# A change to a kernel

A Trainium2 kernel in raw Bass. Each change is traced through the code before it is run; then its result is given, and at the end why.

## The inputs

From the reference program:

~~~python
D_MODEL = 1024
BATCH = 1
SEQ = 512
DEPTH = 2
GRID_W = 64
Q_BLOCK = 128
ROPE_THETA = 10000.0
EPS = 1e-6
GQA_HEADS = 8
GQA_KV_HEADS = 2
GQA_GROUP = GQA_HEADS // GQA_KV_HEADS
GQA_HEAD_DIM = 64
GQA_WIDTH = GQA_HEADS * GQA_HEAD_DIM
GQA_KV_WIDTH = GQA_KV_HEADS * GQA_HEAD_DIM
MLA_HEADS = 8
MLA_Q_RANK = 256
MLA_KV_RANK = 128
MLA_NOPE_DIM = 64
MLA_ROPE_DIM = 32
MLA_V_DIM = 64
MLA_QK_DIM = MLA_NOPE_DIM + MLA_ROPE_DIM
MLA_WIDTH = MLA_HEADS * MLA_V_DIM
MIX_WIDTH = GQA_WIDTH + MLA_WIDTH
IN_SIZES = (GQA_WIDTH, GQA_KV_WIDTH, GQA_KV_WIDTH, MLA_Q_RANK, MLA_KV_RANK + MLA_ROPE_DIM)
IN_WIDTH = sum(IN_SIZES)
IN_OFFSETS = tuple(int(v) for v in np.cumsum(IN_SIZES)[:-1])
MEM_TOKENS = 256
MEM_HEADS = 4
MEM_HEAD_DIM = 128
MEM_WIDTH = MEM_HEADS * MEM_HEAD_DIM
N_EXPERTS = 16
EXPERT_FF = 512
EC_CAPACITY_FACTOR = 2
CTX_LEN = 256
N_GROUPS = 4
GROUP_W = D_MODEL // N_GROUPS
HEAD_DIM = 64
N_HEADS = GROUP_W // HEAD_DIM
NA_WIN_ROWS = 8
NA_WIN_COLS = 16
def setup_inputs(seed=0):
    out = dict(first_inputs(seed))
    for name, value in second_inputs(seed + 1).items():
        if name != "x":
            out[name + "_2"] = value
    return out
def setup_inputs(seed=0):
    import zlib
    import numpy as np
    out = dict(_drawn_inputs(seed))
    spreads = {}
    factors = {'gqa_q_norm': 3.982,
     'gqa_k_norm': 3.686,
     'mla_q_norm': 3.524,
     'out_norm_gqa': 2.927,
     'out_norm_mla': 3.155,
     'ln_mem': 8.0,
     'ln_mem_kv': 8.0,
     'ln_ffn': 3.695,
     'ln_final': 2.809,
     'norm1_g_2': 7.996,
     'norm2_g_2': 4.569,
     'na_rpb_2': 41.251,
     'sgu_ln_g_2': 8.0,
     'sgu_ln_b_2': 8.0,
     'sgu_b_2': 8.0,
     'diff_lq1_2': 8.0,
     'diff_lk1_2': 8.0,
     'diff_lq2_2': 8.0,
     'diff_lk2_2': 8.0,
     'diff_subln_g_2': 64.0,
     'final_g_2': 9.061}
    for name, (base, spread) in spreads.items():
        noise = np.random.default_rng([zlib.crc32(name.encode()), seed]).standard_normal(out[name].shape)
        drawn = base * np.exp(spread * noise) if base else spread * noise
        out[name] = __import__('jax').numpy.asarray(drawn.astype(out[name].dtype))
    for name, factor in factors.items():
        out[name] = (out[name] * factor).astype(out[name].dtype)
    return out
~~~

## The kernel

This version passes the check below. Parts that the changes do not touch are left out, as marked.

~~~python
import math
from contextlib import ExitStack
import numpy as np
import concourse.bass as bass
from concourse import mybir
from concourse.alu_op_type import AluOpType as ALU
F32 = mybir.dt.float32
F32R = mybir.dt.float32r
ACT = mybir.ActivationFunctionType
AX = mybir.AxisListType.X
ADD, MUL, SUB, MAX = ALU.add, ALU.mult, ALU.subtract, ALU.max
P = 128
D = 1024
KD = D // P
T = 512
TB = T // P
CT = 256
L = 2
# ... lines 19 to 29 left out
AHEAD = 3
# ... lines 31 to 104 left out
    feat = np.zeros((P, 2, P))
# ... lines 106 to 153 left out
    lead, (rows, cols) = a.shape[:-2], a.shape[-2:]
# ... lines 155 to 161 left out
ENGINES = ("tensor_step", "vector_step", "scalar_step", "pool_step")
class Steps:
    def __init__(self, known, sems):
        self.known, self.sems, self.at = known, sems, {}
    def put(self, key, value):
        assert key not in self.at, key
        self.at[key] = value
    def after(self, key):
        sem, value = self.known[key] if self.known is not None else ("tensor_step", 1)
        return self.sems[sem], value
class Done:
    def __init__(self, steps, name):
        self.steps, self.name, self.count = steps, name, 0
    def __call__(self, *keys):
        self.count += 1
        for key in keys:
# ... lines 178 to 187 left out
        self.steps, self.name, self.slots, self.n, self.owner, self.former = steps, name, slots, 0, {}, None
    def take(self, key):
        slot = self.n % len(self.slots)
        self.n += 1
        self.former = self.free(self.owner[slot]) if slot in self.owner else None
        self.owner[slot] = key
        self.steps.put(("slot", self.name, key), slot)
        return self.slots[slot]
# ... lines 196 to 211 left out
def build(nc, A, known):
    ctx = ExitStack()
    with ctx:
        def sem(name):
            return ctx.enter_context(nc.semaphore(name))
        tensor_step, vector_step, scalar_step, pool_step = (sem(n) for n in ENGINES)
        sems = dict(zip(ENGINES, (tensor_step, vector_step, scalar_step, pool_step)))
        st = Steps(known, sems)
        after = st.after
        NW = 8
        HI_SLOTS = (5, 6, 7)
# ... lines 223 to 235 left out
        X = sb("x", KD * T)[:, :].rearrange("p (k t) -> p k t", k=KD)
# ... lines 237 to 280 left out
        PO = Ring(st, "PO", banks[6:8])
# ... lines 282 to 322 left out
        for l in range(L):
            def conditioned(q, a, b):
                if l == 0:
                    for k in range(a, b):
                        ada_chunk(l, q, k)
            def cols(name, c):
                packed((name, l), "w_in_2", (l,), c // 256, KD, 256)
# ... lines 330 to 338 left out
            if l == 0:
                chunk(("feat", l), fo[:, o:o + 4 * CT + 256], 4 * CT + 256)
            else:
                chunk(("feat", l), fo[:, o + 4 * CT:o + 4 * CT + 256], 256)
# ... lines 343 to 359 stand in the diff
            outs(1)
            outs(3)
            for n, (kind, s, i) in enumerate(ff_chunks()):
# ... lines 363 to 372 left out
        load_order = [key for key, _, _ in chunks]
        WF = lambda key: ("free", "W", key)
        HIGH_SLOTS = (5, 6, 7)
        LOADED = [i for i in range(NW) if i not in HIGH_SLOTS]
# ... lines 377 to 396 stand in the diff
            if key[0] == "w_four":
                hi_former[key[1]] = [holder[z][1] for z in HI_SLOTS]
            if key[0] == "w_out" and key[2] == 1:
                for z in HI_SLOTS:
# ... lines 401 to 413 left out
        def parts_of(key):
            n = int(np.prod(dims_of[key]))
            return weight_parts_of[high_of[key]][:, 0:n], weight_parts_of[slot_of[key]][:, 0:n]
        used = []
# ... lines 418 to 424 left out
        def paired(c, tag, nk, p_slots, t_slots, spread=None):
# ... lines 426 to 478 left out
        for l in range(L):
# ... lines 480 to 508 left out
            alone = c.rounded(f"df_alone{l}", 4, 4, P)
# ... lines 510 to 523 left out
        def units(kind, l, pairs, blocks, heads=2):
# ... lines 525 to 531 left out
        def na_blocks(l):
# ... lines 533 to 539 stand in the diff
            return ("o" + u[0], u[1], u[2])
        block = ctx.enter_context(nc.Block())
        def small_sem(key):
            name = "load_" + "_".join(str(x) for x in key)
# ... lines 544 to 550 left out
        def _(eng):
            for i in range(4):
                eng.dma_start(X[:, 2 * i:2 * i + 2, :], A["x"].rearrange("(k p) t -> p k t", p=P)[:, 2 * i:2 * i + 2, :]).then_inc(small["xin", i], 16)
            for key, src, dims in chunks:
                if former_of[key]:
                    eng.wait_ge(*after(former_of[key]))
                w = weights[slot_of[key]]
                eng.dma_start(w[:, 0:int(np.prod(dims))] if len(src.shape) == 2 else as_dims(w, dims), src).then_inc(w_sem[slot_of[key]], 16)
        @block.tensor
        def _(eng):
# ... lines 561 to 576 stand in the diff
                    if PB.former:
                        eng.wait_ge(*after(PB.former))
# ... lines 579 to 584 stand in the diff
                            for t in range(len(keys)):
                                mm(o[t], lhs[t][k][part], rhs[k][0], k == 0 and not part, False)
                    for k in ks:
                        if needs_low:
                            eng.wait_ge(*after(needs_low[k]))
                        for t, key in enumerate(keys):
                            i = mm(o[t], lhs[t][k][0], rhs[k][1], False, k == end)
                            if k == end:
                                i.then_inc(*done(("out", key), *(frees[t] if frees else ())))
            def halves(parts, j, ks=range(KD)):
                return [(parts[0][:, k, P * j:P * j + P], parts[1][:, k, P * j:P * j + P]) for k in ks]
            def tile3(key, lhs, rhs, n=T, free=(), needs=()):
                o = PB.take(key)[:, 0:n]
                if PB.former:
                    eng.wait_ge(*after(PB.former))
                for k, ((ah, al), (bh, bl)) in enumerate(zip(lhs, rhs)):
                    if needs:
                        eng.wait_ge(*after(needs[k]))
                    mm(o, ah, bh, k == 0, False)
                    mm(o, ah, bl, False, False)
                    i = mm(o, al, bh, False, k == len(lhs) - 1)
                i.then_inc(*done(("out", key), *free))
# ... lines 607 to 690 left out
            def attend_blocks(pus, S, score, V, blocks, okey, nq, between=None, turn_lag=1, value_lag=2, late=False):
                for i in range(len(pus) + value_lag):
# ... lines 693 to 699 left out
                    if value_lag <= i:
                        pu = pus[i - value_lag]
                        us = heads_of(pu)
                        last = pu[3] == nq(pu) - 1
# ... lines 704 to 708 left out
            for l in range(L):
# ... lines 710 to 750 left out
                def gqa_score(pu):
                    _, _, j, q = pu
# ... lines 753 to 755 left out
                    high, low = S["H5R"], S["L5R"]
# ... lines 757 to 771 left out
                def mla_score(pu):
                    _, _, j, q = pu
# ... lines 774 to 776 left out
                        tile(("S", u), [S["QM"].get((l, h))[0:QK, q * P:q * P + P]], [S["KM"].get((l, h))[0:QK, :]],
                             free=(S["QM"].free((l, h)), S["KM"].free((l, h))) if q == TB - 1 else ())
# ... lines 779 to 827 left out
                def mem_score(pu):
                    _, _, j, q = pu
                    eng.wait_ge(*after(("mqc", l, j)))
                    eng.wait_ge(*after(("mkc", l, j)))
                    tile(("S", pu + (0,)), [S["QT"][:, j, q * P:q * P + P]], [S["KT"][:, j, :]], n=CT)
# ... lines 833 to 999 left out
            def ada(l, q, k, ring):
                if k == 0:
                    ring.take(("ada", l, q))
                    if ring.former:
                        eng.wait_ge(*after(ring.former))
                    eng.wait_ge(*after(("cs",)))
                o = ring.get(("ada", l, q))
                w = weight(("ada", l, q, k))
                for g in range(4):
                    i = mm(o[32 * g:32 * g + 2, :], CS[:, k, :], w[:, 512 * g:512 * g + 512], k == 0, k == KD - 1)
                i.then_inc(*done(WF(("ada", l, q, k)), *((("out", ("ada", l, q)),) if k == KD - 1 else ())))
# ... lines 1011 to 1023 left out
            for l in range(L):
                S = B["four", l]
                H = S["H"]
                if l == 0:
                    for k in range(KD):
                        ada(0, 0, k, PO)
                    ada_turn(0, 0, PB)
                else:
# ... lines 1032 to 1056 stand in the diff
                        wcur[0] = weight_parts(("w_out", l, g))
                        for key in [("y2", l, g, j, i) for j in range(2) for i in range(1 + both)]:
                            eng.wait_ge(*after(key))
                    w = wcur[0]
                    for m in ms:
                        end = (WF(("w_out", l, g)),) if m == KD - 1 else ()
                        tile3(("o2", l, g, m), halves(w, m, range(2)), YP[0], free=() if both else end)
                        if both:
# ... lines 1065 to 1078 stand in the diff
                nb = 6 if both else 4
                for c in range(nb):
# ... lines 1081 to 1089 left out
                if both:
                    norm_sums(("fin1",), S, range(KD), KD, "one1024")
                    wd = as_dims(wf, (4, CT))
                    for j in range(2):
                        tile(("fyc", l, j), [S["UV"][:, TB + c, j, P * i:P * i + P] for i in range(2) for c in range(2)],
                             [wd[:, 2 * i + c, :] for i in range(2) for c in range(2)], n=CT, free=(WF(("feat", l)),) if j else ())
                meet(("sgu", l))
# ... lines 1097 to 1109 stand in the diff
                for j in range(2):
                    for i0, cs in enumerate((range(TB), range(TB, nb))[:1 + both]):
# ... lines 1112 to 1117 left out
                                       S["VS"][:, c, 64 * (2 * j + g):64 * (2 * j + g) + 64], w[:, 2 * j + g, :])
                        i.then_inc(*done(("out", ("sg", l, j, i0)), *((WF(("w_s", l)),) if j == 1 and i0 == both else ())))
# ... lines 1120 to 1127 stand in the diff
                S = B["na", l]
                project_rows("nv", "w_nv", 6)
# ... lines 1130 to 1135 left out
                def na_score(pu):
                    kind, _, j, q = pu
# ... lines 1138 to 1160 left out
                def df_score(u, half):
                    kind, _, j, q, h = u
# ... lines 1163 to 1170 left out
                    alone = S["QZ"][z].get(u)
                    for n, (a, b) in enumerate(((0, "KH"), (0, "KL"), (1, "KH"))):
                        lhs = alone[:, a, :]
# ... lines 1174 to 1225 left out
                for n, (kind, s, i) in enumerate(ff_chunks()):
# ... lines 1227 to 1241 left out
                    else:
                        hid = S["HID"].get((l, s))
                        for m in range(4 * i, 4 * i + 4):
                            c = slice(P * (m % 4), P * (m % 4) + P)
                            for part, cols, N, tag in parts:
                                end = part == parts[-1][0] and m % 4 == 3
# ... lines 1248 to 1256 left out
        def _(eng):
# ... lines 1258 to 1264 left out
            def squares(tag, S, srcs, n=T, needs=None):
                for k, a in enumerate(srcs):
                    if needs:
                        eng.wait_ge(*after(needs(k)))
                    r, key = (S["AC"], tag) if k == 0 and summed_first(tag) else (S["SQ"], (tag, k))
                    s = r.take(key)
                    if r.former:
                        eng.wait_ge(*after(r.former))
                    act(s[:, 0:n], a, ACT.Square).then_inc(*done(("sq", tag, k)))
# ... lines 1274 to 1329 left out
            def split_high(key):
                eng.wait_ge(*after(("w", key)))
                if high_former[key]:
                    eng.wait_ge(*after(high_former[key]))
                act(parts_of(key)[0], raw_of(key)).then_inc(*done(("high", key)))
# ... lines 1335 to 1346 left out
            for l in range(L):
# ... lines 1348 to 1424 left out
                rest = [("w_o", l, 3), ("w_mkv", l, 0), ("w_mkv", l, 1), ("w_mkv", l, 2)]
# ... lines 1426 to 1576 left out
            def ada_rows(l, q, ring):
                eng.wait_ge(*after(("out", ("ada", l, q))))
                eng.wait_ge(*after(("ad0",)))
                if (l, q) != (0, 0):
                    eng.wait_ge(*after(("out", ("adT", l, q - 1) if q else ("adT", 0, 2))))
                for g in range(4):
                    act(AD[32 * g:32 * g + 2, :], ring.get(("ada", l, q))[32 * g:32 * g + 2, :]).then_inc(*done(*((("ad", l, q), ring.free(("ada", l, q))) if g == 3 else ())))
                    eng.wait_ge(scalar_step, done.count)
            for l in range(L):
# ... lines 1586 to 1596 left out
                    block_high(l, S)
# ... lines 1598 to 1611 stand in the diff
                        copy(S["AT"][:, j, cols], key, PB.get(key)[:, 0:n], ("fac", l, j, i))
                for c in range(nb):
# ... lines 1614 to 1619 stand in the diff
                            cols = (slice(0, T), slice(T, T + CT))[i]
                            eng.wait_ge(*after(("yy", l, g, j, i)))
                            act(S["YH"][g][:, j, cols], S["YG"][:, j, cols]).then_inc(*done(("yh", l, g, j, i)))
                for i in range(1 + both):
                    for j in range(2):
                        key = ("fyc", l, j) if i else ("fy", l, j)
                        eng.wait_ge(*after(("out", key)))
                        act(S["YH"][0][:, j, (slice(0, T), slice(T, T + CT))[i]], PB.get(key)[:, 0:(T, CT)[i]]).then_inc(*done(("yh", l, 0, j, i)))
# ... lines 1628 to 1650 left out
                keys = [k for j in range(2) for k in ([(("su", l, j), T)] + ([(("su", l, j, "c"), CT)] if both else []))]
                keys += [(("sv", l, c), 256) for c in range(nb)]
                first_sv = len(keys) - nb
                for i in range(len(keys) + 1):
                    if i < len(keys):
# ... lines 1656 to 1664 stand in the diff
                eng.wait_ge(*after(("bn", l)))
                yy = S["ST"][:, 0:1, 0:nb]
                act(yy, S["BN"][:, 0:nb, 7:8].rearrange("p a b -> p b a"), ACT.Ln, bias=eps()).then_inc(*done())
# ... lines 1668 to 1671 left out
                def high(dst, key, scale, j, i):
# ... lines 1673 to 1685 stand in the diff
                split_high(("w_nv", l))
                if both:
                    ada_rows(0, 2, PO)
                split_high(("w_dv", l))
# ... lines 1690 to 1698 left out
                def na_exps(pu):
# ... lines 1700 to 1704 left out
                    for u in heads_of(pu):
                        eng.wait_ge(*after(("nb", u)))
# ... lines 1707 to 1734 left out
                def df_exp(u, half):
# ... lines 1736 to 1740 left out
                    eng.wait_ge(*after(("nb", u, half)))
# ... lines 1742 to 1747 left out
                    act(p[:, 0:n], PB.get_pair(("S", u, half))[:, 0:n], ACT.Exp, bias=s[:, half:half + 1],
                        accum_out=total).then_inc(*done(PB.free(("S", u, half)), ("e", u, half)))
# ... lines 1750 to 1756 left out
                def df_squares(j):
                    for i in range(1 + both):
                        cols = (slice(0, T), slice(T, T + CT))[i]
                        squares((("od", "odc")[i], l, j), S, [S["YG"][:, j, cols]], (T, CT)[i], lambda k: ("od2", l, j, i))
                def df_roots(j):
                    root(("od", l, j), S, PB)
                    if both:
# ... lines 1764 to 1782 stand in the diff
                        df_squares(0)
                    if i == len(us) // 2 + DF_POST:
# ... lines 1785 to 1801 left out
                def high(n):
                    kind, s, i = order[n]
# ... lines 1804 to 1843 left out
        def _(eng):
# ... lines 1845 to 1879 left out
            def apply(tag, S, src, dst, gains, names, n=T, ring=PO, frees=()):
                y = rstd(tag, S, ring, n)
                for k in range(len(src)):
                    keys = names(k) + ((S["Y"].free(tag),) if k == len(src) - 1 else ()) + (tuple(frees[k]) if frees else ())
# ... lines 1884 to 1890 left out
                    eng.tensor_reduce(s[:, 0:1], PB.get(("S", u))[:, 0:n], AX, MAX, negate=True).then_inc(*done(("nb", u)))
# ... lines 1892 to 1898 left out
                    eng.tensor_copy(pt[:, 0:blocks, :], PB.get_pair(("T", u))[:, 0:blocks * P].rearrange("p (c q) -> p c q", c=blocks)).then_inc(*done(PB.free(("T", u)), ("pt", u, 0)))
# ... lines 1900 to 1930 left out
            def split_low(key):
                eng.wait_ge(*after(("high", key)))
                high, low = parts_of(key)
                tt(low, raw_of(key), high, SUB).then_inc(*done(("split", key)))
# ... lines 1935 to 1941 left out
            for l in range(L):
# ... lines 1943 to 1954 left out
                def gqa_norm(t):
# ... lines 1956 to 1958 left out
                    apply(("g", l, t), S, [PB.get(("raw", l, t))], [q], lambda k: v1("gqa_q" if t else "gqa_k", l), lambda k: (("qn", l, t),),
                          frees=[(PB.free(("raw", l, t)),)])
# ... lines 1961 to 1985 left out
                apply(("ckv", l), S, [PB.get(("ckv", l))], [S["CKV"]], lambda k: v1("mla_kv", l), lambda k: (("ckvn", l),),
                      frees=[(PB.free(("ckv", l)),)])
# ... lines 1988 to 2031 left out
                rest = [("w_o", l, 3), ("w_mkv", l, 0), ("w_mkv", l, 1), ("w_mkv", l, 2)]
# ... lines 2033 to 2188 left out
            def mod_norm(n, l, S, H, both, parts):
                for r in range(2 if both else 1):
# ... lines 2191 to 2194 left out
                    for k in range(KD + 2):
                        if k < KD:
                            stt(H[:, k, cols], (X, C)[r][:, k, :], (G1, G2)[n - 1][l][:, k, r:r + 1], y, MUL, MUL).then_inc(*done(("h", tag, k), *((S["Y"].free(tag),) if k == KD - 1 else ())))
                        if n == 2 and k >= 2:
                            eng.wait_ge(*after(("hh", tag, k - 2)))
                            stt(parts["HL"][:, k - 2, cols], H[:, k - 2, cols], ADA[l][:, 22 + k, r:r + 1], parts["HH"][:, k - 2, cols], ADD, SUB).then_inc(*done(("h2", tag, k - 2)))
# ... lines 2201 to 2214 left out
            for l in range(L):
                both = l == 0
                S = B["four", l]
                if l:
                    split_low(("w_four", l))
                    for other in meet(("four", l)):
                        eng.wait_ge(*other)
                    mod_norm(1, l, S, S["H"], True, S)
# ... lines 2223 to 2229 stand in the diff
                    eng.wait_ge(vector_step, done.count)
# ... lines 2231 to 2236 stand in the diff
                        stt(S["H"][:, k, T:T + CT], C[:, k, :], G1[0][:, k, 1:2], yc, MUL, MUL).then_inc(*done(("h", tag, k), *((S["Y"].free(tag),) if k == KD - 1 else ())))
                split_low(("w_u", l))
                nb = 6 if both else 4
                def add_out(g, ms=range(KD)):
                    last = g == 3
                    for m in ms:
                        key = ("o2", l, g, m)
                        eng.wait_ge(*after(("out", key)))
                        stt(X[:, m, :], PB.get(key), ADA[l][:, 16 + m, 0:1], X[:, m, :], MUL, ADD).then_inc(*done(PB.free(key), *((("x", ("o2", l), m),) if last else ())))
                        if both:
                            key = ("o2c", l, g, m)
                            eng.wait_ge(*after(("out", key)))
                            stt(C[:, m, :], PB.get(key)[:, 0:CT], ADA[l][:, 16 + m, 1:2], C[:, m, :], MUL, ADD).then_inc(*done(PB.free(key), *((("c", ("o2", l), m),) if last else ())))
                def branch_low(g, js=range(2)):
                    for j in js:
                        for i in range(1 + both):
                            cols = (slice(0, T), slice(T, T + CT))[i]
                            eng.wait_ge(*after(("yh", l, g, j, i)))
                            tt(S["YL"][:, j, cols], S["YG"][:, j, cols], S["YH"][g][:, j, cols], SUB).then_inc(*done(("y2", l, g, j, i)))
# ... lines 2256 to 2279 left out
                keys = []
                for j in range(2):
                    keys.append((("su", l, j), T, S["U"][:, j, 0:T]))
                    if both:
                        keys.append((("su", l, j, "c"), CT, S["U"][:, j, T:T + CT]))
                keys += [(("sv", l, c), 256, S["VS"][:, c, :]) for c in range(nb)]
                for i in range(len(keys) + 1):
                    if i < len(keys):
# ... lines 2288 to 2304 stand in the diff
                    v = S["VS"][:, c, :]
                    ts(v, v, S["BN"][:, c, 6:7], S["ST"][:, 0, c:c + 1], SUB, MUL).then_inc(*done())
# ... lines 2307 to 2309 left out
                    tt(v, v, v2("sgu_beta", l, n=256), ADD).then_inc(*done(("vs", l, c)))
# ... lines 2311 to 2317 stand in the diff
                    eng.wait_ge(*after((key[0] + "h", l, j, i)))
                    stt(S[dst][:, j, cols], PB.get(key)[:, 0:(T, CT)[i]], scale, S[high][:, j, cols], MUL, SUB).then_inc(*done(PB.free(key), (key[0] + "l", l, j, i)))
                for j in range(2):
# ... lines 2321 to 2326 stand in the diff
                        n = (TB, 2)[i]
                        cols = (slice(0, T), slice(T, T + CT))[i]
                        eng.wait_ge(*after(("out", key)))
                        bias = v2("sgu_b", l, 128 * j, n=128).unsqueeze(1).broadcast_to([P, n, P])
                        tt(S["TM"][:, 0:n * P].rearrange("p (c q) -> p c q", c=n), PB.get(key)[:, 0:n * P].rearrange("p (c q) -> p c q", c=n), bias, ADD).then_inc(*done(PB.free(key)))
# ... lines 2332 to 2340 stand in the diff
                split_low(("w_nv", l))
# ... lines 2342 to 2351 left out
                def na_tops(pu):
                    for u in heads_of(pu):
# ... lines 2354 to 2359 left out
                        if pu[0] == "nc":
                            eng.wait_ge(*after(("out", ("Sc", u))))
                            eng.tensor_reduce(s[:, 0:1], PB.get(("Sc", u))[:, 0:CT], AX, MAX, negate=True).then_inc(*done(("nb", u)))
# ... lines 2363 to 2365 left out
                        eng.tensor_tensor_reduce(p[:, 0:T], PB.get(("S", u)), S["BM"].get(u), -1.0, 3.0e38, ADD, ALU.min,
                                                 s[:, 0:1]).then_inc(*done(PB.free(("S", u)), S["BM"].free(u)))
# ... lines 2368 to 2380 left out
                tiles4 = [(n, j) for j in range(2) for n in ("dq", "dk")]
                def df_rope(n, j):
# ... lines 2383 to 2387 left out
                    keys = (("dqc", l, j, 0), S["TA"].free((l, n, j))) if n == "dq" else (("drope", l, n, j),)
                    tt(S["Q"][:, j, 0:T] if n == "dq" else a, a, S["TBB"], ADD).then_inc(*done(S["QR"].free((l, n, j)), *keys))
                    eng.wait_ge(vector_step, done.count)
                def df_low(j):
                    high, low, key = S["KH"], S["KL"], ("dk", l, j, "c")
# ... lines 2393 to 2395 left out
                    tt(low[:, j, 0:T], S["TA"].get((l, "dk", j)), high[:, j, 0:T], SUB).then_inc(*done(("dkl", l, j, 0), S["TA"].free((l, "dk", j))))
                def df_top(u, half):
# ... lines 2398 to 2404 left out
                    eng.tensor_reduce(s[:, half:half + 1], PB.get_pair(key)[:, 0:T + CT if u[0] == "d" else CT], AX, MAX, negate=True).then_inc(*done(("nb", u, half)))
# ... lines 2406 to 2415 left out
                def df_post(j):
                    for i in range(1 + both):
                        y = S["YG"][:, j, (slice(0, T), slice(T, T + CT))[i]]
# ... lines 2419 to 2434 stand in the diff
                    if i < len(us):
# ... lines 2436 to 2445 left out
                    if DF_LAG + 1 < i and df_ends(us[i - DF_LAG - 2]):
# ... lines 2447 to 2452 stand in the diff
                for other in meet(("ff", l)):
                    eng.wait_ge(*other)
                S = B["ff", l]
                def low(n):
                    kind, s, i = order[n]
# ... lines 2458 to 2461 left out
                for n, (kind, s, i) in enumerate(order):
# ... lines 2463 to 2467 left out
                    if kind == "ff1":
                        for m in range(2 * i, 2 * i + 2):
# ... lines 2470 to 2472 left out
                            tt(hid[:, 4 + m, 0:N], t[:, 0:N], hid[:, m, 0:N], SUB).then_inc(*done(("hid", l, s, m), S["RT"].free((l, s, m))))
# ... lines 2474 to 2489 left out
        def _(eng):
# ... lines 2491 to 2555 left out
            for l in range(L):
# ... lines 2557 to 2567 left out
                for n, u in enumerate(units("n", l, range(2), TB)):
                    _, _, j, q, h = u
# ... lines 2570 to 2576 left out
                    eng.wait_ge(*other)
# ... lines 2578 to 2602 stand in the diff
            add_squares(B["fin2"], [(("fin2",), T)])
# ... lines 2604 to 2608 left out
    one = np.zeros((P, N1), f)
    two = np.zeros((P, N2), f)
# ... lines 2611 to 2635 left out
def kernel(**inputs):
# ... lines 2637 to 2657 left out
    _, steps = program(None)
# ... lines 2659 to 2662 left out
~~~

## The check

Each version is built for the chip and then run in the instruction-level simulator with its race detector on. The run must end, and the outputs must be finite and agree with the reference within bounds. A version can fail by a data race, a semaphore race, a deadlock, NaN or inf, wrong values, a read of memory that it has not written, or a refusal by the build. The simulator fills memory that was never written with NaN and refuses most reads of bytes that still belong to an earlier tile.

## Change 1, to the kernel above

~~~diff
--- before.py
+++ after.py
@@ -343,17 +343,19 @@
             chunk(("cos_n", l), fo[:, 0:TB * T], TB, T)
             chunk(("sin_n", l), fo[:, TB * T:2 * TB * T], TB, T)
             cols("w_u", 1024)
-            conditioned(1, AHEAD, AHEAD + 4)
             cols("w_sv", 1280)
-            conditioned(1, AHEAD + 4, KD)
+            conditioned(1, AHEAD, AHEAD + 3)
             outs(0)
+            conditioned(1, AHEAD + 3, KD)
             cols("w_nq", 256)
-            conditioned(2, 0, 4)
+            conditioned(2, 0, 2)
+            cols("w_nk", 512)
+            conditioned(2, 2, 3)
             chunk(("w_s", l), A["sgu_wT"][l], 4, P)
-            cols("w_nk", 512)
-            conditioned(2, 4, KD)
             outs(2)
+            conditioned(2, 3, 5)
             cols("w_nv", 768)
+            conditioned(2, 5, KD)
             cols("w_dv", 2048)
             cols("w_dq", 1536)
             cols("w_dk", 1792)
@@ -377,20 +379,33 @@
         BLOCK_LOADED, BLOCK_HIGH = (0, 1, 2), (3, 4)
         is_split = lambda key: key[0] in ("w_in", "w_o", "w_mkv", "w_mq", "w_mo", "ff1", "ff2") + IN_BLOCK
         IN_BLOCK = ("w_four", "w_u", "w_sv", "w_nq", "w_nk", "w_nv", "w_dv", "w_dq", "w_dk", "w_out")
+        PLACES = [dict(feat=1, cos_n=2, sin_n=4, w_u=(0, 3), w_sv=(1, 4), w_out0=(0, 3), w_nq=(1, 4), w_nk=(0, 3), w_s=2, w_out2=(1, 4), w_nv=(0, 3),
+                       w_dv=(1, 4), w_dq=(2, 3), w_dk=(0, 4), w_out1=(1, 3), w_out3=(2, 4)),
+                  dict(feat=1, cos_n=2, sin_n=4, w_u=(0, 3), w_sv=(1, 4), w_out0=(2, 3), w_nq=(0, 4), w_nk=(2, 3), w_s=1, w_out2=(0, 4), w_nv=(1, 3),
+                       w_dv=(2, 4), w_dq=(0, 3), w_dk=(1, 4), w_out1=(2, 3), w_out3=(0, 4))]
+        def place(key):
+            name = key[0] + str(key[2]) if key[0] == "w_out" else key[0]
+            if name in PLACES[0]:
+                at = PLACES[key[1]][name]
+                return at if type(at) is tuple else (at, None)
+            if key[:2] == ("ada", 0) and key[2]:
+                return ((1, 2, 4)[key[3]] if key[2] == 1 and key[3] < AHEAD else 2, None)
+            return None, None
+        by_age, high_by_age = list(BLOCK_LOADED), list(BLOCK_HIGH)
         def fills(key):
             if key[0] in ("w_gate", "w_up", "w_down") and not (key[2] == PAIRS - 1 and key[0] != "w_gate" and key[1] == 0) or key[:3] == ("ada", 0, 0):
                 return range(NW)
-            if key[0] in ("ff1", "ff2") or key in [("w_out", l, g) for l in range(L) for g in (1, 3)]:
+            if key[0] in ("ff1", "ff2") or key[:2] == ("ada", 1):
                 return BLOCK_LOADED + HI_SLOTS
+            if key[0] == "w_four":
+                by_age.sort(key=lambda z: holder[z][0])
+                high_by_age.sort(key=lambda z: holder[z][0])
+            at = 0 if key[0] == "w_four" else place(key)[0]
+            return LOADED if at is None else ((by_age + high_by_age)[at],)
+        def fills_high(key):
             if key[0] in IN_BLOCK:
-                return BLOCK_LOADED
-            if key[:2] == ("ada", 1):
-                return BLOCK_LOADED + HI_SLOTS
-            if key[0] in ("feat", "cos_n", "sin_n", "w_s", "ada"):
-                return BLOCK_LOADED + BLOCK_HIGH
-            return LOADED
-        def fills_high(key):
-            return BLOCK_HIGH if key[0] in ("ff1", "ff2") + IN_BLOCK else HIGH_SLOTS
+                return ((by_age + high_by_age)[3 if key[0] == "w_four" else place(key)[1]],)
+            return BLOCK_HIGH if key[0] in ("ff1", "ff2") else HIGH_SLOTS
         hi_former = {}
         slot_of, former_of, high_of, high_former, loads, holder = {}, {}, {}, {}, [0] * NW, [(-1, None)] * NW
         for n, key in enumerate(load_order):
@@ -533,7 +548,7 @@
             return blocks_of("n", l, range(2), TB) + (blocks_of("nc", l, range(2), 2) if l == 0 else [])
         def df_units(l):
             return [u for j in range(2) for u in units("d", l, [j], TB) + (units("dc", l, [j], 2) if l == 0 else [])]
-        DF_LAG, DF_POST, BESIDE = 2, 6, 4
+        DF_LAG, DF_POST, BESIDE = 2, 6, 2
         def df_ends(u):
             return u[4] == 1 and u[3] == (TB if u[0] == "d" else 2) - 1
         def df_okey(u):
@@ -561,16 +576,16 @@
             done = Done(st, "tensor_step")
             meet = done.meet
             def weight(key):
-                assert load_order[len(used)] == key, (load_order[len(used)], key)
+                assert key in slot_of and key not in used, key
                 used.append(key)
                 eng.wait_ge(*after(("w", key)))
                 return as_dims(weights[slot_of[key]], dims_of[key])
-            def weight_parts(key):
-                assert load_order[len(used)] == key, (load_order[len(used)], key)
+            def weight_parts(key, ready="split"):
+                assert key in slot_of and key not in used, key
                 used.append(key)
-                eng.wait_ge(*after(("split", key)))
+                eng.wait_ge(*after((ready, key)))
                 return [as_dims(a, dims_of[key]) for a in parts_of(key)]
-            def joint3(keys, lhs, rhs, groups, n=T, needs_high=(), needs_low=(), frees=()):
+            def joint3(keys, lhs, rhs, groups, n=T, needs_high=(), needs_low=(), frees=(), parts_of=None):
                 o = []
                 for key in keys:
                     o.append(PB.take(key)[:, 0:n])
@@ -579,6 +594,8 @@
                 end = groups[-1][-1]
                 for ks in groups:
                     for part in range(2):
+                        if part and parts_of:
+                            eng.wait_ge(*after(("split", parts_of)))
                         for k in ks:
                             if needs_high and not part:
                                 eng.wait_ge(*after(needs_high[k]))
@@ -1032,25 +1049,26 @@
                     meet(("four", l))
                 both = l == 0
                 HX, HC = [[(S["HI"][:, k, cols], S["HT"][:, k, cols]) for k in range(KD)] for cols in (slice(0, T), slice(T, T + CT))]
-                def project(key, name, js=range(2), ctx_too=True, w=None, then=None, free=None):
+                def project(key, name, js=range(2), ctx_too=True, w=None, then=(), free=None):
                     w = weight_parts((name, l)) if w is None else w
+                    then = list(then)
                     for j in js:
                         end = (WF((name, l)),) + ((free,) if free else ()) if j == 1 else ()
                         tile3((key, l, j), halves(w, j), HX, free=() if ctx_too else end)
-                        if then:
-                            then()
-                        if ctx_too:
-                            tile3((key, l, j, "c"), halves(w, j), HC, CT, free=end)
-                            if then:
-                                then()
+                        for _ in range(1 + ctx_too):
+                            if _:
+                                tile3((key, l, j, "c"), halves(w, j), HC, CT, free=end)
+                            beside_tile = then.pop(0) if then else None
+                            if beside_tile:
+                                beside_tile()
                     return w
-                def project_rows(key, name, nb, then=None):
+                def project_rows(key, name, nb, then=()):
                     w = weight_parts((name, l))
                     for c in range(nb):
                         tile3((key, l, c), [(S["HI"][:, k, c * P:c * P + P], S["HT"][:, k, c * P:c * P + P]) for k in range(KD)],
                               [(w[0][:, k, :], w[1][:, k, :]) for k in range(KD)], 256, free=(WF((name, l)),) if c == nb - 1 else ())
-                        if then:
-                            then()
+                        if c < len(then) and then[c]:
+                            then[c]()
                 def out_proj(g, ms=range(KD)):
                     YP = [[(S["YH"][g][:, k, cols], S["YL"][:, k, cols]) for k in range(2)] for cols in (slice(0, T), slice(T, T + CT))]
                     if ms[0] == 0:
@@ -1065,14 +1083,14 @@
                             tile3(("o2c", l, g, m), halves(w, m, range(2)), YP[1], CT, free=end)
                         if g == 3 and m >= 2:
                             norm_pairs(2, l, S, [m - 2])
-                wp = weight_parts(("w_four", l))
+                wp = weight_parts(("w_four", l), "high")
                 if both:
                     for k in range(AHEAD):
                         ada(0, 1, k, PO)
                 for cols, n, tag, P2 in (("", T, "n1x", HX), ("c", CT, "n1c", HC))[:1 + both]:
                     last = (WF(("w_four", l)),) if both == (cols == "c") else ()
                     joint3([("fa", l, j, "c") if cols else ("fa", l, j) for j in range(2)], [halves(wp, j) for j in range(2)], P2, [range(KD)], n,
-                           [("hh", (tag, l), k) for k in range(KD)], [("h2", (tag, l), k) for k in range(KD)], [(), last])
+                           [("hh", (tag, l), k) for k in range(KD)], [("h2", (tag, l), k) for k in range(KD)], [(), last], ("w_four", l))
                 wf = weight(("feat", l))
                 for key in [("fac", l, j, i) for j in range(2) for i in range(1 + both)]:
                     eng.wait_ge(*after(key))
@@ -1097,13 +1115,18 @@
                 S = B["sgu", l]
                 rest = {1: list(range(AHEAD, KD)), 2: list(range(KD))}
                 def some(q):
-                    return (lambda: rest[q] and ada(0, q, rest[q].pop(0), PO)) if both else None
-                project("su", "w_u", ctx_too=both, then=some(1))
-                project_rows("sv", "w_sv", nb, some(1))
+                    return (lambda: ada(0, q, rest[q].pop(0), PO)) if both else None
+                if both:
+                    some(1)()
+                project("su", "w_u", ctx_too=both, then=[some(1), None] * 2)
+                project_rows("sv", "w_sv", nb, [None, some(1)] * 2)
                 if both:
                     ada_turn(0, 1, PB)
-                out_proj(0)
-                project("nq", "w_nq", ctx_too=both, then=some(2))
+                for at, end in ((0, 3), (3, 6), (6, KD)):
+                    out_proj(0, range(at, end))
+                    if both and end < KD:
+                        some(2)()
+                project("nq", "w_nq", ctx_too=both, then=[some(2)])
                 w = weight(("w_s", l))
                 for key in [("vs", l, c) for c in range(nb)]:
                     eng.wait_ge(*after(key))
@@ -1120,8 +1143,11 @@
                 if not both:
                     for k in range(KD):
                         eng.wait_ge(*after(("h2", ("n1c", l), k)))
-                project("nk", "w_nk", then=some(2))
-                out_proj(2)
+                project("nk", "w_nk", then=[some(2), None] * 2)
+                for at in (2, 4, 6, KD):
+                    out_proj(2, range(at - 2, at))
+                    if both and at < KD:
+                        some(2)()
                 if both:
                     ada_turn(0, 2, PB)
                 meet(("na", l))
@@ -1598,14 +1624,14 @@
                 else:
                     root(("n1c", 0), S, n=CT)
                     root(("n1x", 0), S, bias=v1("eps_squared"))
+                    ada_rows(0, 0, PO)
                     split_high(("w_four", 0))
-                    ada_rows(0, 0, PO)
                     for n in range(3):
                         eng.wait_ge(*after(hi_former[l][n]))
                     block_high(l, S)
                 nb = 6 if both else 4
                 if both:
-                    squares(("fin1",), S, [X[:, k, :] for k in range(KD)])
+                    pass
                 for i, (cols, n) in enumerate(((slice(0, T), T), (slice(T, T + CT), CT))[:1 + both]):
                     for j in range(2):
                         key = ("fa", l, j, "c") if i else ("fa", l, j)
@@ -1614,6 +1640,8 @@
                     for j in range(2):
                         copy(S["UV"][:, c, j, :], ("uv", l, c, j), PB.get(("uv", l, c, j))[:, 0:256], ("uvc", l, c, j))
                 split_high(("w_u", l))
+                if both:
+                    squares(("fin1",), S, [X[:, k, :] for k in range(KD)])
                 def branch_high(g, js=range(2)):
                     for j in js:
                         for i in range(1 + both):
@@ -1656,9 +1684,9 @@
                         gelu_in(*keys[i])
                     if i:
                         gelu_mid(*keys[i - 1])
-                    if i == first_sv:
+                    if i == first_sv + 2:
                         split_high(("w_out", l, 0))
-                    if both and i == first_sv + 2:
+                    if both and i == first_sv + 4:
                         ada_rows(0, 1, PO)
                 split_high(("w_nq", l))
                 exp_set()
@@ -1673,13 +1701,14 @@
                     cols = (slice(0, T), slice(T, T + CT))[i]
                     eng.wait_ge(*after(("out", key)))
                     act(S[dst][:, j, cols], PB.get(key)[:, 0:(T, CT)[i]], scale=scale).then_inc(*done((key[0] + "h", l, j, i)))
-                split_high(("w_nk", l))
                 for j in range(2):
                     high("QH", ("nq", l, j), 64 ** -0.5, j, 0)
                     if both:
                         high("QH", ("nq", l, j, "c"), 64 ** -0.5, j, 1)
+                    if j == 0:
+                        split_high(("w_nk", l))
+                branch_high(2)
                 split_high(("w_out", l, 2))
-                branch_high(2)
                 for j in range(2):
                     high("KH", ("nk", l, j), 1.0, j, 0)
                     high("KH", ("nk", l, j, "c"), 1.0, j, 1)
@@ -1764,19 +1793,17 @@
                         root(("odc", l, j), S, PB, CT)
                 tiles4 = [(n, j) for j in range(2) for n in ("dq", "dk")]
                 for t in range(5):
+                    if t == 3:
+                        split_high(("w_out", l, 1))
                     if t < 4:
                         df_raw(*tiles4[t])
                     if 1 <= t:
                         df_high(*tiles4[t - 1])
+                eng.wait_ge(*after(("hi_dead", l)))
+                branch_high(1)
+                split_high(("w_out", l, 3))
                 us = df_units(l)
                 for i in range(len(us) + DF_LAG + 1):
-                    if i == 1:
-                        eng.wait_ge(*after(("hi_dead", l)))
-                        branch_high(1)
-                    if i == 2:
-                        split_high(("w_out", l, 1))
-                    if i == len(us) // 2:
-                        split_high(("w_out", l, 3))
                     if i == len(us) // 2 + DF_POST + 2:
                         branch_high(3, [0])
                     if i == len(us) // 2 + DF_POST - 1:
@@ -2223,7 +2250,6 @@
                 else:
                     yc = rstd(("n1c", 0), S, PO, CT)
                     y = rstd(("n1x", 0), S, PO, T, EPS * EPS)
-                    split_low(("w_four", 0))
                     ada_columns(0, 0, PB)
                     ada_gain(0, 1)
                     tt(final[:, 2 * KD:3 * KD], G1[0][:, :, 0], gf, MUL).then_inc(*done())
@@ -2231,6 +2257,7 @@
                     tag = ("n1x", 0)
                     for k in range(KD):
                         stt(S["H"][:, k, 0:T], X[:, k, :], final[:, 2 * KD + k:2 * KD + k + 1], y, MUL, MUL).then_inc(*done(("h", tag, k), *((S["Y"].free(tag),) if k == KD - 1 else ())))
+                    split_low(("w_four", 0))
                     block_low(0, S)
                     tag = ("n1c", 0)
                     for k in range(KD):
@@ -2288,17 +2315,18 @@
                         gelu_a(*keys[i][:2])
                     if i:
                         gelu_b(*keys[i - 1])
-                    if i == len(keys) - nb:
+                    if i == len(keys) - nb + 2:
                         split_low(("w_out", l, 0))
                 if both:
                     ada_columns(0, 1, PB)
-                split_low(("w_nq", l))
                 for c in range(nb):
                     eng.bn_stats(S["BN"][:, c, 0:6], S["VS"][:, c, :]).then_inc(*done())
                     eng.wait_ge(vector_step, done.count)
                     eng.bn_aggr(S["BN"][:, c, 6:8], S["BN"][:, c, 0:6]).then_inc(*done(*((("bn", l),) if c == nb - 1 else ())))
                     eng.wait_ge(vector_step, done.count)
                     add_out(0, [c])
+                    if c == 2:
+                        split_low(("w_nq", l))
                 eng.wait_ge(*after(("bny", l)))
                 newton(S["ST"][:, 0, 0:nb], S["BN"][:, 0:nb, 7], S["ST"][:, 1, 0:nb])
                 for c in range(nb):
@@ -2311,7 +2339,6 @@
                     eng.wait_ge(vector_step, done.count)
                     if nb + c < KD:
                         add_out(0, [nb + c])
-                split_low(("w_nk", l))
                 def low(dst, high, key, scale, j, i):
                     cols = (slice(0, T), slice(T, T + CT))[i]
                     S = B["na", l]
@@ -2321,6 +2348,8 @@
                     low("QL", "QH", ("nq", l, j), 64 ** -0.5, j, 0)
                     if both:
                         low("QL", "QH", ("nq", l, j, "c"), 64 ** -0.5, j, 1)
+                    if j == 0:
+                        split_low(("w_nk", l))
                 for j in range(2):
                     for i in range(1 + both):
                         key = ("sg", l, j, i)
@@ -2332,9 +2361,9 @@
                         eng.wait_ge(vector_step, done.count)
                         tt(S["YG"][:, j, cols], S["TM"][:, 0:n * P], S["U"][:, j, cols], MUL).then_inc(*done(("yy", l, 2, j, i)))
                         eng.wait_ge(vector_step, done.count)
-                split_low(("w_out", l, 2))
                 branch_low(2)
                 begun = meet(("na", l))
+                split_low(("w_out", l, 2))
                 for j in range(2):
                     low("KL", "KH", ("nk", l, j), 1.0, j, 0)
                     low("KL", "KH", ("nk", l, j, "c"), 1.0, j, 1)
@@ -2419,16 +2448,15 @@
                         apply((("od", "odc")[i], l, j), S, [y], [y], lambda k: LAM[l][:, 5:6], lambda k: (("yy", l, 3, j, i),), n=(T, CT)[i], ring=PB)
                 split_low(("w_dk", l))
                 for n, j in tiles4:
+                    if (n, j) == ("dq", 1):
+                        split_low(("w_out", l, 1))
                     df_rope(n, j)
                     if n == "dk":
                         df_low(j)
                 us = df_units(l)
                 for i in range(len(us) + DF_LAG + 2):
-                    if i == 2:
+                    if i == 1:
                         branch_low(1)
-                        split_low(("w_out", l, 1))
-                    if i == len(us) // 2:
-                        split_low(("w_out", l, 3))
                     if i == len(us) // 2 + DF_POST + 3:
                         branch_low(3, [0])
                     beside(1)(i)
@@ -2447,6 +2475,7 @@
                         u = us[i - DF_LAG - 2]
                         c = int(u[0] == "dc")
                         out_scaled(df_okey(u), S, (T, CT)[c], S["YG"][:, u[2], (slice(0, T), slice(T, T + CT))[c]], ("od2", l, u[2], c))
+                split_low(("w_out", l, 3))
                 df_post(1)
                 branch_low(3, [1])
                 add_out(3)
@@ -2578,25 +2607,31 @@
                 S = B["df", l]
                 eng.dma_start(S["TAB"], A["k_tabs"].rearrange("p (a t) -> p a t", a=6)[:, 4:6, :]).then_inc(small[("tab2", l)], 16)
                 eng.wait_ge(*after(("tab2", l)))
+                eng.memset(S["QZ0"].bitcast(F32), 0.0).then_inc(*done())
+                def alone_queries(us):
+                    eng.wait_ge(pool_step, done.count)
+                    for u in us:
+                        kind, _, j, q, h = u
+                        at = q * P + (0 if kind == "d" else T)
+                        eng.wait_ge(*after(("dqc", l, j, int(kind == "dc"))))
+                        for half in range(2):
+                            z = 2 * h + half
+                            r = slice(32 * z, 32 * z + 32)
+                            ring = S["QZ"][z]
+                            alone = ring.take(u)
+                            if ring.former:
+                                eng.wait_ge(*after(ring.former))
+                            eng.tensor_copy(alone[r, 0, :], S["Q"][r, j, at:at + P]).then_inc(*done())
+                            eng.wait_ge(pool_step, done.count)
+                            eng.tensor_tensor(alone[r, 1, :], S["Q"][r, j, at:at + P], alone[r, 0, :], SUB).then_inc(*done(("qz", u, half)))
+                us = df_units(l)
                 for j in range(2):
                     for n in ("dq", "dk"):
                         cosine(("dqr", l, n, j), (l, n, j), S, S["TAB"][:, 0, :])
-                eng.memset(S["QZ0"].bitcast(F32), 0.0).then_inc(*done())
-                eng.wait_ge(pool_step, done.count)
-                for u in df_units(l):
-                    kind, _, j, q, h = u
-                    at = q * P + (0 if kind == "d" else T)
-                    eng.wait_ge(*after(("dqc", l, j, int(kind == "dc"))))
-                    for half in range(2):
-                        z = 2 * h + half
-                        r = slice(32 * z, 32 * z + 32)
-                        ring = S["QZ"][z]
-                        alone = ring.take(u)
-                        if ring.former:
-                            eng.wait_ge(*after(ring.former))
-                        eng.tensor_copy(alone[r, 0, :], S["Q"][r, j, at:at + P]).then_inc(*done())
+                    if j == 0:
+                        alone_queries(us[:3])
                         eng.wait_ge(pool_step, done.count)
-                        eng.tensor_tensor(alone[r, 1, :], S["Q"][r, j, at:at + P], alone[r, 0, :], SUB).then_inc(*done(("qz", u, half)))
+                alone_queries(us[3:])
                 add_squares(S, [(("n2x", l), T), (("n2c", l), CT)][:2 - l])
                 for other in meet(("ff", l)):
                     eng.wait_ge(*other)
~~~

### Trace

1. Hunks in order.
- Load list: moves `conditioned` pieces, `w_nk`, `w_s`.
- `PLACES`/`fills`/`fills_high`: fixed weight slots 0 to 4.
- `BESIDE` 4 to 2.
- `weight`, `weight_parts`, `joint3`: order assert relaxed, `ready` key, late wait on `split`.
- `project`/`project_rows`: `then` becomes a list.
- `w_four`: first pass on "high".
- Tensor: ada pieces spread over su, sv, out_proj 0, nq, nk, out_proj 2.
- Scalar: `ada_rows(0,0)`, fin1 squares, and several `split_high`/`branch_high` moved.
- Vector: the matching `split_low`/`branch_low` moved.
- Pool: `QZ0` memset earlier, three units of `alone_queries` between cosines.

2. Are all ada pieces used exactly once? `rest[1]` is 3..7, five pieces. `some(1)()` takes 3; `[some(1), None] * 2` over su's four tiles takes 4, 5; `[None, some(1)] * 2` over sv c=1,3 takes 6, 7. `rest[2]` has eight: 0, 1 in out_proj 0 (ends 3 and 6), 2 in nq, 3, 4 in nk, 5, 6, 7 after out_proj 2's first three groups. No pop from an empty list, and k = 7 comes last, so `("out", ("ada", l, q))` is raised. For l = 1 `some` gives None and `if beside_tile` skips it.

3. Can the in-order load queue block? Each load waits `former_of`, so a former must be freed before anything behind it in the queue is needed. Layer 0, by position:
- ada(0,1,0..2) at 1, 2, 4; feat 1, cos_n 2, sin_n 4 follow the same places. Those ada pieces run before `joint3`, which precedes feat.
- w_u (0,3) follows w_four, freed by `last`.
- w_sv (1,4) follows feat and, for its high half, sin_n; both end in the four phase.
- ada(0,1,3) at 2 follows cos_n; 4 and 5 follow their predecessors. Piece 5 is used after su's third tile.
- w_out0 (0,3) follows w_u, freed on su's last tile. ada 6, 7 come behind it and are used in sv, later. This closes.

4. Continuing: w_nq (1,4) follows w_sv, freed at sv c=5; ada(0,2,0), (0,2,1) behind it are used in out_proj 0. w_nk (0,3) follows w_out0, freed at m=7, after those two. ada(0,2,2) behind w_nk is needed after nq's first tile, beyond that free. w_s at 2 follows ada(0,2,2), and w_s is first read after nq. w_out2 (1,4) follows w_nq. ada(0,2,3) follows w_s, freed by the last sg, before nk. w_nv (0,3) follows w_nk; ada 5..7 behind it are used in out_proj 2, after nk. w_dv (1,4) follows w_out2, w_dq (2,3) ada 7 and w_nv, w_dk (0,4) w_nv and w_dv, w_out1 (1,3) w_dv and w_dq, w_out3 (2,4) w_dq and w_dk. Every former is an earlier user on the tensor queue.

5. Layer 1: w_out0 (2,3) follows cos_n/w_u; w_nq (0,4) w_u/w_sv; w_nk (2,3) w_out0; w_s 1 w_sv; w_out2 (0,4) w_nq; w_nv (1,3) w_s/w_nk; w_dv (2,4) w_nk/w_out2; the rest likewise. No raw half and high half share a slot. The code that records holders of high halves is left out; `high_former` is still awaited in `split_high`.

6. Does the tensor read a low half of w_four too soon? Pass `part` 0 reads `lhs[t][k][0]`, the high half, guarded by "high". Before `part` 1, `eng.wait_ge(*after(("split", parts_of)))`. The argument shadows the function only inside `joint3`, which does not call it. On vector, `split_low(("w_four", 0))` now sits after the first stt loop; nothing before it needs the fa results. Scalar's `ada_rows` waits for ada(0,0), issued before w_four's use, and `ada_turn` gets its rows earlier. No cycle.

7. fin1 squares after `split_high(("w_u", l))`: w_u waits for w_four's free, raised before feat, and the tensor needs the squares only at `norm_sums(("fin1",)`, after the uv tiles. Could `add_out(0)` overwrite X first? It waits for o2, which waits y2, which waits yh; yh stands later on scalar's monotone counter, so the squares have completed.

8. Gelu: scalar splits w_out0 at `first_sv + 2`, vector at `len(keys) - nb + 2`, the same i; with nb = 4 both are reached. `ada_rows(0,1)` at `first_sv + 4` waits for ada 7, issued behind sv c=3, and sv 4 has already been awaited there. This costs no cycle.

9. nq/nk: scalar does the j=0 highs, then `split_high(w_nk)`; vector does the j=0 lows, then `split_low(w_nk)`. w_nk's former, w_out0, ends before nq. `split_low(w_nq)` at c == 2 lies inside the bn loop, but its high half precedes scalar's `bn` wait, and out_proj 0 does not need it. `branch_high(2)` before the w_out2 split needs yy, from sg, which waits on vs and w_s, not on w_out2. Clean.

10. df, scalar t == 3: `split_high(w_out,1)` waits the load (w_dv done) and w_dq's free. Scalar has then passed `df_raw` of (dq,1). Vector waits for it at ("dq",1), after `df_rope`(dk,0), which is what `df_high(dk,0)` on scalar needs. No circle in the printed lines; the tensor's df projection order is left out. `hi_dead` and w_out3 wait for dk, which precede the scores.

11. `BESIDE` = 2 with `branch_low(1)` at i == 1: y2 precedes vector's first add_out(1) if the constant is a start index; the definition is left out. `split_low(w_out,3)` stands before `df_post(1)`, and out_proj 3 needs y2 of j=1, later still.

12. Pool: does `alone_queries(us[:3])` block before the j=1 cosines? It waits `dqc` of j=0, produced by `df_rope("dq",0)`, whose cosine is done. The ring: `c.rounded(f"df_alone{l}", 4, 4, P)` against `alone[r, 0/1, :]` suggests four z's with two slots of two parts. If h runs innermost, three units use h0 twice and h1 once, so no former exists. With h outermost the third would wait on a score needing j=1. The `units` body is left out; this is the riskiest point.

13. The memset now runs before the cosines but after the phase wait `eng.wait_ge(*other)`, and `eng.wait_ge(pool_step, done.count)` opens `alone_queries`. The Trainium skill states that consecutive Pool instructions are no barrier between Q7 cores; that wait supplies the order.

14. Weighing: no fault follows from the printed lines. The residual risk is a deadlock, at the QZ rings or in the unseen df order. The riskiest new access, part 1 of w_four, is closed by the `split` wait in `joint3`. The forecast is a pass.

Verdict before the run: it passes the check (chance of passing: 80 in 100).

### Result

The version passed the check. It also gave the right result on a Trainium2 chip.

## Why change 1 passed

A near version failed with a data race:

~~~text
RaceCondition: Serialization hazard (Pool instruction with Q7 core 0 reading SBUF partitions 32-47 then Pool instruction with Q7 core 2 reading SBUF partitions 32-47): the earlier instruction is Pool instruction #134 and engine Pool is only synchronized with Pool instructions through #133 when the current instruction issues; two Q7 cores both reading, or both writing, the same 16 SBUF partitions at the same time can corrupt data and hang the Pool engine (seen on trn2 hardware). Make the Pool engine wait for the earlier instruction's completion before it issues the current one.
Earlier instruction:
[cut]
~~~

From that version to this one:

~~~diff
--- before.py
+++ after.py
@@ -2631,4 +2631,5 @@
                     if j == 0:
                         alone_queries(us[:3])
+                        eng.wait_ge(pool_step, done.count)
                 alone_queries(us[3:])
                 add_squares(S, [(("n2x", l), T), (("n2c", l), CT)][:2 - l])
~~~

The weakest place is the exit from the early `alone_queries(us[:3])`. Its last instruction is `eng.tensor_tensor(alone[r, 1, :], ...)`. Inside the loop a wait follows only the `tensor_copy`, so that subtract is still open when the function returns. It reads from `r = slice(32 * z, 32 * z + 32)`, and cores are counted from the operand's start. For z = 1, core 0 therefore reads partitions 32-47.

Next come the j = 1 `cosine` calls. If their operands start at partition 0 (the body is left out), core 2 reads partitions 32-47.

The near version lacked only the `eng.wait_ge(pool_step, done.count)` after the call. Its message names exactly these cores and partitions, with Pool synchronized through #133 and the earlier instruction #134. The pair is likely the third unit's last subtract (h = 0, z = 1) and the first following cosine instruction. The added wait covers that subtract.

The rule on two cores sharing 16 partitions comes from the message. The Trainium skill's GPSIMD page supports the premise that consecutive Pool instructions are not a barrier between cores.

In the original kernel all cosines preceded the query loop, and `eng.wait_ge(pool_step, done.count)` stood before that loop. Between queries, different z read disjoint partitions, and the same z keeps the same core mapping.

The trace in hindsight. The forecast was right. The deciding place was only half reached: step 13 raised the Pool core rule but applied it to the entry, "`eng.wait_ge(pool_step, done.count)` opens `alone_queries`". The wait that closes the exit, before the j = 1 cosines, was never named, and step 14 gave the w_four read as the riskiest access.

Steps 3 and 4 recount correctly against `PLACES` and the list order.

Steps 5, 10, 11 and 12 rested partly on left-out lines: the holder records, the df order, the `BESIDE` use, and the ring and `units` bodies. The pass settles that no deadlock arises there in the checked run. The partitions in the race message do not by themselves settle the order in `units`: the third unit has h = 0 with h innermost or outermost.

To carry over. When Pool work on partition slices is moved between Pool work starting at another partition, check a completion wait at both entry and exit, since a wait inside the loop may leave the last instruction uncovered.
